# A change to a kernel

A Trainium2 kernel in raw Bass. Each change is traced through the code before it is run; then its result is given, and at the end why.

## The inputs

From the reference program:

~~~python
D_MODEL = 1024
BATCH = 1
SEQ = 256
DEPTH = 1
PLE_DIM = 256
CHUNK = 128
A_GROUPS = 8
A_GROUP_DIM = D_MODEL // A_GROUPS
A_WIDTH = A_GROUPS * A_GROUP_DIM
B_HEADS = 8
B_QK_DIM = 64
B_V_DIM = 2 * B_QK_DIM
B_QK_WIDTH = B_HEADS * 2 * B_QK_DIM
B_WIDTH = B_HEADS * B_V_DIM
Q_BLOCK = 128
ROPE_THETA = 10000.0
LN_EPS = 1e-5
RMS_EPS = 1e-5
DEEPNORM_ALPHA = (2 * DEPTH) ** 0.25
DEEPNORM_BETA = (8 * DEPTH) ** -0.25
IN_SIZES = (A_WIDTH, A_WIDTH, A_WIDTH, B_QK_WIDTH, B_QK_WIDTH, B_WIDTH, B_WIDTH, D_MODEL, D_MODEL)
IN_WIDTH = sum(IN_SIZES)
IN_OFFSETS = tuple(int(o) for o in np.cumsum(IN_SIZES)[:-1])
B_V_OFFSET = 3 * A_WIDTH + 2 * B_QK_WIDTH
MLA_HEADS = 8
MLA_Q_LORA = 256
MLA_KV_LORA = 128
MLA_NOPE = 64
MLA_ROPE = 32
MLA_V = 64
MLA_QK = MLA_NOPE + MLA_ROPE
MLA_WIDTH = MLA_HEADS * MLA_V
FOX_HEADS = 8
FOX_HEAD_DIM = 64
FOX_WIDTH = FOX_HEADS * FOX_HEAD_DIM
IN_COLS = MLA_Q_LORA + MLA_KV_LORA + MLA_ROPE + 3 * FOX_WIDTH + FOX_HEADS + 2 * D_MODEL
def setup_inputs(seed=0):
    out = dict(first_inputs(seed))
    for name, value in second_inputs(seed + 1).items():
        if name != "x":
            out[name + "_2"] = value
    return out
def setup_inputs(seed=0):
    import zlib
    import numpy as np
    out = dict(_drawn_inputs(seed))
    spreads = {}
    factors = {'a_ln_g': 5.131,
     'a_ln_b': 5.83,
     'a_b_s': 2.785,
     'b_lam_k1': 8.0,
     'b_lam_q2': 8.0,
     'b_subln_g': 6.486,
     'g_mix_norm_2': 3.579,
     'g_q_lat_2': 8.0,
     'g_kv_lat_2': 6.692,
     'g_final_2': 7.84,
     'g_ffn_norm_2': 2.908}
    for name, (base, spread) in spreads.items():
        noise = np.random.default_rng([zlib.crc32(name.encode()), seed]).standard_normal(out[name].shape)
        drawn = base * np.exp(spread * noise) if base else spread * noise
        out[name] = __import__('jax').numpy.asarray(drawn.astype(out[name].dtype))
    for name, factor in factors.items():
        out[name] = (out[name] * factor).astype(out[name].dtype)
    return out
~~~

## The kernel

This version passes the check below. Parts that the changes do not touch are left out, as marked.

~~~python
from contextlib import ExitStack
import concourse.bass as bass
from concourse import mybir
F32 = mybir.dt.float32
I32 = mybir.dt.int32
F32R = mybir.dt.float32r
ALU = mybir.AluOpType
ACT = mybir.ActivationFunctionType
AX = mybir.AxisListType
NS = 6
NH = 6
NE = 15
# ... lines 13 to 18 left out
class Waits:
    def __init__(self, e):
        self.e, self.met = e, {}
    def wait_ge(self, sem, v):
        if self.met.get(sem.name, 0) < v:
            self.met[sem.name] = v
            self.e.wait_ge(sem, v)
class Events:
    def __init__(self, sem, names=()):
        self.sem, self.n, self.at = sem, 0, {}
# ... lines 29 to 32 left out
        self.at[name] = self.n
        return self.n
class Side:
# ... lines 36 to 40 left out
    def step(self, n):
        while self.jobs and n:
            n -= 1
            if next(self.jobs[0], self) is self:
# ... lines 45 to 50 left out
def two_blocks(nc, D, out):
    ctx = ExitStack()
    with ctx:
        def sem(name):
            return ctx.enter_context(nc.semaphore(name))
# ... lines 56 to 58 left out
        def place(name, shape, dt=F32, at=None):
# ... lines 60 to 62 left out
            off = pos[0] if at is None else at
            if at is None:
# ... lines 65 to 84 left out
        ring = place("ring", [128, NS, 2048])
        hl = place("hl", [128, NH, 1024], F32R)
        rlo = place("rlo", [128, NS, 2048], F32R, at=X0)
# ... lines 88 to 98 left out
        macc = place("macc", [128, 2, 512])
# ... lines 100 to 135 left out
        def half(c):
            return slice(512 * c, 512 * c + 512)
# ... lines 138 to 158 left out
        cond, nlam, subg = st[:, 8:16], st[:, 1:2], brd[:, 256:384]
# ... lines 160 to 166 left out
        loads, pieces, blocks, mods, once = [], [], {}, {}, {}
# ... lines 168 to 175 left out
        def slot(i):
            return ring[:, i % NS, :]
        def in_slot(buf, i):
            return buf[:, i % NS, :]
        def add_pieces(name, i, width, nk, view):
            for q in range(nk // 2):
                blocks.setdefault(name, []).append(len(pieces))
                raw, low = (view(in_slot(buf, i))[:, 2 * q:2 * q + 2, :] for buf in (ring, rlo))
                pieces.append((i, raw, width, low))
        def add_weights(name, W, a, k0, width=512):
            i = load("weights", (slice(0, 4 * width), 4, kn(W, a, a + width)[:, k0:k0 + 4]))
            add_pieces(name, i, width, 4, lambda s: s[:, 0:4 * width].rearrange("p (k n) -> p k n", k=4))
        for name in ("q0 q1 k0 k1 v0 v1 za0 m0 za1 ua0 m1 ua1 va0 m2 va1 aln zb0 ws zb1 m3 gb0 gb1 m6 ga0 ga1 m7 "
# ... lines 189 to 191 left out
            if kind == "m":
                c = int(name[1:])
                mods[c] = [load("mod", (slice(0, 2048), 4, kn(D["w_mod"], 512 * c, 512 * c + 512)[:, k0:k0 + 4]))
                           for k0 in (0, 4)]
            elif kind in FIRST:
                for k0 in (0, 4):
                    add_weights(name, WI, 512 * (FIRST[kind] + int(c)), k0)
            elif name in SECOND:
                for k0 in (0, 4):
                    add_weights(name, W2, SECOND[name], k0)
            elif kind in ("om", "of"):
                add_weights(name, D[WIDE[kind]], 512 * int(c), 0)
            elif kind in WIDE:
                for k0 in (0, 4):
                    add_weights(name, D[WIDE[kind]], 512 * int(c), k0)
# ... lines 207 to 220 left out
            elif name == "c0":
                for k0 in (0, 4):
                    i = load("weights", (slice(0, 416), -4, kn(W2, 0, 416)[:, k0:k0 + 4]),
                             (slice(416, 424), -4, kn(W2, 1952, 1960)[:, k0:k0 + 4]))
# ... lines 225 to 228 left out
        slot_sem = [sem(f"slot{j}") for j in range(NS)]
        slot_at, slot_n = [], [0] * NS
        for i, (_, parts) in enumerate(loads):
            slot_n[i % NS] += 16 * len(parts)
            slot_at.append(slot_n[i % NS])
        last_piece = {i: g for g, (i, *_) in enumerate(pieces)}
        order = [name for name in blocks]
        nloads, npieces = len(loads), len(pieces)
        BEHIND = (("bb0 bb1", 4), ("wo0 wo1", 4), ("c0", 4),)
        run_of, steps_of, pe_at, begun, used = {}, {}, {}, {}, {}
        for name in order:
            names, lag = next((r for r in BEHIND if name in r[0].split()), (name, 0))
            names = names.split()
            run_of[name] = names[0]
            if name == names[0]:
                ps = [g for q in names for g in blocks[q]]
                steps_of[name] = []
                for s in range(len(ps) + lag):
                    t = sum(len(v) for v in steps_of.values())
                    halves = [(ps[s], 0)] if s < len(ps) else []
                    halves += [(ps[s - lag], 1)] if s >= lag else []
                    for g, m in halves:
                        pe_at[(g, m)] = len(pe_at) + 1
                        (used if m else begun)[g] = t
                    steps_of[name].append((t, halves))
        names_of = {lead: [q for q in order if run_of[q] == lead] for lead in steps_of}
        block_of = {g: (name, n) for name in order for n, g in enumerate(blocks[name])}
# ... lines 256 to 259 left out
        def hi_of(g):
            return hl[:, g % NH, 0:2 * pieces[g][2]].rearrange("p (k n) -> p k n", k=2)
        place2 = [(len(loads) + q) % NS for q in range(NS)] + [11, 12, 6, 7, 8, 9, *range(13, NE), 10]
# ... lines 263 to 276 left out
                         (("g", 0), ("g", 1), ("u", 0), ("u", 1))):
                load2((w, E + q), 8, pk(D["w_exp_gate_2" if w == "g" else "w_exp_up_2"][E + q], 8))
            if E == 0:
                load2("sd", 2, kn(D["w_sh_down_2"], 0, 1024))
            else:
                downs(E - 2)
        downs(62)
        slot2_sem = [sem(f"slotb{j}") for j in range(NE)]
        def slot2(name):
            a = place_at[place2[at2[name] % NE]]
            return slots_all[:, a:a + 2048]
        def here2(name):
            i = at2[name]
            return slot2_sem[i % NE], 16 * (i // NE + 1)
        def both_slots(e_, k):
            a, b = (place_at[place2[at2[(w, e_)] % NE]] for w in "gu")
            v = slots_all[:, a + 256 * k:a + 256 * k + 256]
            return bass.AP(v.tensor, v.offset, [list(v.ap[0]), [b - a, 2], [1, 256]])
        consts_in, x_in, gb_in, gfin_in = (sem(n) for n in ("consts_in", "x_in", "gb_in", "gfin_in"))
        first_in = sem("first_in")
# ... lines 297 to 303 stand in the diff
        ws_set, va_n, ya_set, yb_set, hn_a, hn_v = (sem(n) for n in ("ws_set", "va_n", "ya_set", "yb_set", "hn_a", "hn_v"))
        vln_v, vln_a, p_hi, p_lo, merged, merged2 = (sem(n) for n in ("vln_v", "vln_a", "p_hi", "p_lo", "merged", "merged2"))
        ln_v, ln_a, x2_set, sq_a, rt_v, rt_a, xn_set, h_lo = (sem(n) for n in (
            "ln_v", "ln_a", "x2_set", "sq_a", "rt_v", "rt_a", "xn_set", "h_lo"))
        lat_v, lat_a, lat_set, roped2, fz_v, fz_a, lf_set, fx_set = (sem(n) for n in (
            "lat_v", "lat_a", "lat_set", "roped2", "fz_v", "fz_a", "lf_set", "fx_set"))
        r2_set, sq2_a, rt2_v, rt2_a, xp_v, xp_a = (sem(n) for n in ("r2_set", "sq2_a", "rt2_v", "rt2_a", "xp_v", "xp_a"))
        sel_set, gt_set, rk_set, cnt_set, silu_a, sh_v, pick, gate_set, sh_pe, comb, th_g, two_set = (sem(n) for n in (
            "sel_set", "gt_set", "rk_set", "cnt_set", "silu_a", "sh_v", "pick", "gate_set", "sh_pe", "comb", "th_g", "two_set"))
        fin_v, fin_a, root_v, root_a, res_v = (sem(n) for n in ("fin_v", "fin_a", "root_v", "root_a", "res_v"))
        ov_w, ov_pe, ov_act, ov_dve = (sem(n) for n in ("ov_w", "ov_pe", "ov_act", "ov_dve"))
        BY_DVE = ("ple", "ba", "bb", "wo", "om", "of", "wp")
        SHARED = ("c0", "fq", "fk", "fv")
        ev_a, ev_v = Events(sem("ev_a")), Events(sem("ev_v"))
        for lead in steps_of:
            for name, m in ((name, m) for m in range(2) for name in names_of[lead]):
                dve = name.rstrip("01") in BY_DVE or (name in SHARED and m == 0)
                (ev_v if dve else ev_a).add((name, m))
        def evacuated(name, m):
            ev = ev_v if (name, m) in ev_v.at else ev_a
            return ev.sem, ev.at[(name, m)]
        pe_aux, aux_a, aux_v, aux_p = (Events(sem(n)) for n in ("pe_aux", "aux_a", "aux_v", "aux_p"))
        aux_names, bank_no, last_in, was_in = [], {}, {}, {}
        def aux(name, by, at=None):
            pe_aux.add(name)
            {"v": aux_v, "a": aux_a, "p": aux_p}[by].add(name)
            bank_no[name] = at if at is not None else 4 + len(aux_names) % 4
            was_in[name] = last_in.get(bank_no[name])
            last_in[bank_no[name]] = name
            aux_names.append(name)
        def read(name):
            ev = next(q for q in (aux_v, aux_a, aux_p) if name in q.at)
            return ev.sem, ev.at[name]
        MOD_IN, MOD_SUM = {}, {}
        SUM_AT = {}
        for c in mods:
            n = next(n for n, name in enumerate(order) if pieces[blocks[name][-1]][0] > mods[c][1])
            MOD_IN.setdefault(order[n], []).append(c)
            n += 2
            at = SUM_AT.get(c, order[n] if n < len(order) else "end")
            MOD_SUM.setdefault(at, []).append(c)
# ... lines 345 to 350 stand in the diff
            if 1 <= s < 9:
                aux(("t", s - 1), "a")
            if s >= 2:
                aux(("o", s - 2), "v")
        def aux_pair(n0, s):
            if s < 4:
                aux(("s2", n0 + s, 0), "a"), aux(("s2", n0 + s, 1), "a")
            if 1 <= s < 5:
                aux(("t2", n0 + s - 1, 0), "v"), aux(("t2", n0 + s - 1, 1), "a")
            if s >= 2:
                aux(("o2", n0 + s - 2), "v")
        def aux_turn(name, by, groups=(0, 4)):
            for n, (j0, m) in enumerate((j0, m) for j0 in groups for m in range(2)):
                aux((name, m, j0), by[n % len(by)])
        def aux_tokens(name, m, by):
            for j0 in (0, 4):
                aux((name, m, j0), by)
        BY_TOKENS = ("mT", "hT",)
        def turn_order(name, groups):
            if name in BY_TOKENS:
# ... lines 371 to 376 left out
        for name in order:
            if name == run_of[name]:
                for c in (c for q in names_of[name] for c in MOD_SUM.get(q, ())):
                    aux(("mod", c), "v")
            for s in HEADS_IN.get(name, ()):
# ... lines 382 to 389 left out
            for n0, s in (q for v in PAIRS_IN.get(name, ()) for q in v):
# ... lines 391 to 414 left out
        for c in MOD_SUM.get("end", ()):
            aux(("mod", c), "v")
        aux_dense = len(aux_names)
        experts = iter(range(10 ** 6))
        def aux_x(name, by):
            aux(name, by, next(experts) % 4)
# ... lines 421 to 453 left out
            for j0, m in turn_order(name, groups):
                th.add((name, m, j0))
        for i in range(NP):
            th.add(("d", i, 0)), th.add(("d", i, 1))
        PAIR_TO = {"yaT": (L1, 0), "ybT": (L0, 0), "mT": (L1, 0), "hT": (L0, 0), "omT": (L1, 0), "ofT": (L1, 4),
                   "mT2": (L0, 0)}
        def pair_of(name, m, j0, q):
            L, k0 = PAIR_TO[name]
            return L[:, q, k0 + j0:k0 + j0 + 4, tok(m)]
        def stats_at(n):
            return 16 + 16 * (n % 3)
        consts = (
            (posi[:, :], D["pos"]), (invf[:, :], row("k_invf", 48)), (cols[:, :], D["cols"]), (brd[:, :], row("small", 456)),
            (ident[:, :], D["k_mats"][:, 0]), (mneg[:, :], D["k_mats"][:, 3]), (tri[:, :], D["k_mats"][:, 1]),
            (stri[:, :], D["k_mats"][:, 2]), (iota[:, :], D["k_iota"]),
        )
        loads2_of = list(at2)
        def freed_by(i):
            kind = loads[i][0]
            if kind == "weights":
                return used[last_piece[i]] + 1
            if kind == "mod":
                c = next(q for q in mods if i in mods[q])
                before = before_mod.get(c)
                return begun[blocks["k0"][0] if before is None else
                             next(blocks[name][0] for name in MOD_SUM if before in MOD_SUM[name])]
            after = {"aln": "zb0", "wsT": "zb1", "pT": "pg0", "ln": "wo1", "qup": "fv", "kvup": "fv"}[kind]
            return used[blocks[after][-1]] + 1
        ready_with, at_piece = [], 0
        for t, halves in (step for v in steps_of.values() for step in v):
            first = at_piece
            while at_piece < npieces and (at_piece < NH or used[at_piece - NH] < t) and all(
                    freed_by(q) <= t for q in range(pieces[at_piece][0] - NS + 1)):
                at_piece += 1
            assert all(g < at_piece for g, m in halves), t
            ready_with.append(range(first, at_piece))
        wg_, wu_, wd_ = (ring2[:, q, :] for q in range(3))
        wgk_, wuk_ = (v.rearrange("p (k n) -> p k n", k=8) for v in (wg_, wu_))
        wdk_ = wd_.rearrange("p (k n) -> p k n", k=2)
        def over(body):
            def f(e):
                many = e.value_load(cnt[0:1, 0:1], min_val=0, max_val=256)
                with e.If(many > CAP):
                    body(e)
            return f
        def ov_sync(e):
            with e.Fori(0, 64) as i:
                e.wait_ge(ov_pe, i * 4 + 1)
                e.dma_start(wg_.rearrange("p (k n) -> p k n", k=8), D["w_exp_gate_2"][bass.ds(i, 1)]
                            .rearrange("e (p k) n -> p (e k) n", k=8)).then_inc(ov_w, 16)
                e.dma_start(wu_.rearrange("p (k n) -> p k n", k=8), D["w_exp_up_2"][bass.ds(i, 1)]
                            .rearrange("e (p k) n -> p (e k) n", k=8)).then_inc(ov_w, 16)
                e.dma_start(wdk_, D["w_exp_down_2"][bass.ds(i, 1)]
                            .rearrange("e (k p) n -> p (e k) n", p=128)).then_inc(ov_w, 16)
            e.wait_ge(ov_pe, 4 * 64 + 1)
        def ov_tensor(e):
            e.sem_inc(ov_pe, 1)
            with e.Fori(0, 64) as i:
# ... lines 512 to 533 left out
        def ov_scalar(e):
            with e.Fori(0, 64) as i:
                for m in range(2):
                    e.wait_ge(ov_pe, i * 4 + 2 + m)
                    e.activation(sh_[:, m, 0:256], PS[m][:, 0:256], ACT.Silu).then_inc(ov_act, 1)
                e.wait_ge(ov_pe, i * 4 + 4)
                e.activation(sh_[:, :, 512:768], PS[2][:, :].rearrange("p (m n) -> p m n", m=2), ACT.Copy)\
                 .then_inc(ov_act, 1)
        def ov_vector(e):
            with e.Fori(0, 64) as i:
                for m in range(2):
                    e.wait_ge(ov_act, i * 3 + 1 + m)
                    e.scalar_tensor_tensor(out=sh_[:, m, 256:512], in0=PS[m][:, 256:512],
                                           scalar=GTV[:, m, bass.ds(i, 1)], in1=sh_[:, m, 0:256],
                                           op0=ALU.mult, op1=ALU.mult).then_inc(ov_dve, 1)
            e.wait_ge(ov_pe, 4 * 64 + 1)
        block = ctx.enter_context(nc.Block())
        @block.sync
        def _(e):
            w = Waits(e)
            def freed(i):
                kind = loads[i][0]
                if kind == "weights":
# ... lines 557 to 563 stand in the diff
                    w.wait_ge(x2_set, 4)
                elif kind == "pT":
                    w.wait_ge(p_hi, 1)
                    w.wait_ge(p_lo, 1)
                else:
                    name = {"wsT": ("sa", 1, 1), "qup": ("qu", 1, 1), "kvup": ("kv", 1, 1)}[kind]
                    w.wait_ge(pe_aux.sem, pe_aux.at[name])
            for i, (kind, parts) in enumerate(loads):
                if i >= NS:
                    freed(i - NS)
                if i == 0:
                    src = parts[0][2]
                    def part_of_x(q):
                        e.dma_start(XTF[:, 2 * q:2 * q + 2, :], D["xT"][:, 2 * q:2 * q + 2]).then_inc(xt_in[q], 16)
                    for q, s in enumerate((first_in, slot_sem[0])):
                        part_of_x(q)
                        e.dma_start(slot(0)[:, 1024 * q:1024 * q + 1024].rearrange("p (a b) -> p a b", a=2),
                                    src[:, 2 * q:2 * q + 2]).then_inc(s, 16)
                    part_of_x(2)
                    part_of_x(3)
                    continue
                for cols_, rows, src in parts:
                    dst = slot(i)[:, cols_]
                    if rows > 0:
                        dst = dst.rearrange("p (a b) -> p a b", a=rows)
                    elif rows < 0:
                        dst = slot(i)[:, 0:4 * 424].rearrange("p (k n) -> p k n", k=4)[:, :, cols_]
                    e.dma_start(dst, src).then_inc(slot_sem[i % NS], 16)
            for i, (k, src) in enumerate(loads2):
                j = place2[i % NE]
                if i >= NE:
                    name = loads2_of[i - NE]
                    if name == "router":
                        w.wait_ge(pe_aux.sem, pe_aux.at["router"])
                    elif name in ("sg", "su"):
                        w.wait_ge(pe_aux.sem, pe_aux.at[("sh", 1)])
                    elif name == "sd":
                        w.wait_ge(sh_pe, 1)
                    elif name[0] == "d":
                        w.wait_ge(pe_aux.sem, pe_aux.at[("d", name[1] // 2, 1)])
                    else:
                        w.wait_ge(pe_aux.sem, pe_aux.at[("gu", name[1] // 2)])
                elif j < 6:
                    freed(max(q for q in range(nloads) if q % NS == j))
                elif j < 9:
                    w.wait_ge(pe_w, both(max(g for g in range(npieces) if g % NH in (2 * j - 12, 2 * j - 11))))
                elif j in (11, 12):
                    w.wait_ge(pe_w, both(blocks["om1"][-1]))
                else:
                    w.wait_ge(pe_w, 2 * npieces)
                    if j > 12:
                        w.wait_ge(*evacuated("wp1", 1))
                        w.wait_ge(sq2_a, 4)
                        w.wait_ge(*read(("mod", 11)))
                dst = slot2(loads2_of[i])[:, 0:k * src.shape[2]].rearrange("p (a b) -> p a b", a=k)
                e.dma_start(dst, src).then_inc(slot2_sem[i % NE], 16)
            for j in range(NE):
                w.wait_ge(slot2_sem[j], 16 * ((len(loads2) - 1 - j) // NE + 1))
            w.wait_ge(comb, 2 * NP)
            w.wait_ge(aux_v.sem, aux_v.n)
            w.wait_ge(aux_a.sem, aux_a.n)
            w.wait_ge(cnt_set, 1)
            over(ov_sync)(e)
            for m in range(2):
                w.wait_ge(res_v, 2 * m + 1)
                e.dma_start(out[tok(m), half(0)], fb[:, m, half(0)]).then_inc(outs[0], 16)
        @block.gpsimd
        def _(e):
# ... lines 632 to 650 stand in the diff
                    w.wait_ge(slot_sem[i % NS], slot_at[i])
                    v = slot(i)[:, 0:1024].rearrange("p (g t) -> p g t", g=8)
                    e.affine_select(out=v, in_=v, compare_op=ALU.is_ge, fill=0.0, base=0, pattern=[[0, 8], [1, 128]],
                                    channel_multiplier=-1).then_inc(ws_set, 1)
                if name == "gb1":
                    w.wait_ge(ya_set, 2)
                    e.dma_start(B(0), D["x"]).then_inc(x_in, 16)
                if name == "bb0":
                    w.wait_ge(yb_set, 2)
# ... lines 660 to 667 stand in the diff
                if i >= 2:
                    w.wait_ge(pe_aux.sem, pe_aux.at[("p", i - 2)])
                for r in range(2):
                    s = slice(64 * r, 64 * r + 64)
                    x = e.tensor_copy(two[s, i % 2, :].rearrange("p (e c) -> p e c", e=2),
                                      spread(ident[s, 64 * r + 2 * i:64 * r + 2 * i + 2], 64))
                x.then_inc(two_set, 1)
            w.wait_ge(pe_aux.sem, pe_aux.at[("g", NP // 4 - 1, 7)])
            e.dma_start(gfin[:, :], row("g_final_2", 1024)).then_inc(gfin_in, 16)
        @block.tensor
        def _(e):
            w = Waits(e)
            def mm(o, l, r, start, stop):
                return e.matmul(o, l, r, start=start, stop=stop)
            def tr(o, i):
                n = i.shape[0]
                return e.transpose(o, i, ident[0:n, 0:n])
            def take(name):
                if was_in_bank(name):
                    w.wait_ge(*read(was_in_bank(name)))
                return bank(name)
            def taken(x):
                x.then_inc(pe_aux.sem, 1)
# ... lines 691 to 700 left out
                        b = take((name, m, j0))
                        ready(m, j0)
                        for j in range(4):
                            x = tr(b[0:width, 128 * j:128 * j + 128], src(m, j0 + j))
                        taken(x)
            def turn_tokens(name, m, src, ready):
                for j0 in (0, 4):
                    b = take((name, m, j0))
                    ready(m, j0)
                    for j in range(4):
                        x = tr(b[:, 128 * j:128 * j + 128], src(m, j0 + j))
                    taken(x)
            def spread_tokens(name, m, src, diag, ready):
                for j0 in (0, 4):
                    b = take((name, m, j0))
                    ready(m, j0)
                    for j in range(4):
                        x = mm(b[:, 128 * j:128 * j + 128], src(m, j0 + j), diag(m), True, True)
                    taken(x)
            def mod_sum(c):
# ... lines 721 to 727 stand in the diff
                elif kind in (0, 1):
                    for f in range(4):
                        x = mm(b[:, f:f + 1], acc[:, 128 * f:128 * f + 128], ones[:, 0:1], True, True)
                else:
                    for k in range(8):
                        x = mm(b[64 * h:64 * h + 64, k:k + 1], acc.rearrange("p (q k) -> p k q", k=8)[:, k, :],
                               ones[:, 0:1], True, True)
                taken(x)
            def between(name, n):
                if n < len(HEADS_IN.get(name, ())):
                    head(HEADS_IN[name][n])
                for n0, s in PAIRS_IN[name][n] if name in PAIRS_IN else ():
                    pair(n0, s, 96 if n0 else 66, V2 if n0 else FV)
            def project(lead, L, ready, at={}):
                for name in names_of[lead]:
                    for c in MOD_SUM.get(name, ()):
                        mod_sum(c)
                four = len(blocks[lead]) == 4
                for s, (_, halves) in enumerate(steps_of[lead]):
                    for g, m in halves:
                        w.wait_ge(hi, g + 1)
                        w.wait_ge(lo, g + 1)
                        hi_g, lo_g = hi_of(g), pieces[g][3]
                        name, n = block_of[g]
                        o = PS[bank_of[name] + m][:, 0:pieces[g][2]]
                        if n == 0 and two_before[name]:
                            w.wait_ge(*evacuated(two_before[name], m))
                        for k in range(2):
# ... lines 756 to 759 left out
                            x = mm(o, L[:, 0, kk, tok(m)], lo_g[:, k, :], False, kk == 2 * len(blocks[name]) - 1)
                        x.then_inc(pe_w, 1)
# ... lines 762 to 831 left out
            for name in ("q0", "q1", "k0", "k1", "v0"):
# ... lines 833 to 839 left out
            wsT = slot(once["wsT"])[:, 0:1024].rearrange("p (g t) -> p g t", g=8)
# ... lines 841 to 881 left out
            def latents_up():
                iq, ikv = once["qup"], once["kvup"]
                wq = slot(iq)[:, 0:1536].rearrange("p (k n) -> p k n", k=2)
                wkv = slot(ikv)[:, 0:1024]
                wait_read(("lT", 0), ("lT", 1))
                for c in range(2):
                    for m in range(2):
                        b = take(("qu", c, m))
                        w.wait_ge(slot_sem[iq % NS], slot_at[iq])
# ... lines 891 to 893 left out
                for c in range(2):
                    for m in range(2):
                        b = take(("kv", c, m))
                        w.wait_ge(slot_sem[ikv % NS], slot_at[ikv])
                        taken(mm(b[:, :], LT[:, 2, tok(m)], wkv[:, half(c)], True, True))
# ... lines 899 to 921 left out
            for c in MOD_SUM.get("end", ()):
# ... lines 923 to 1009 left out
            def combine(i, m, last):
                wait_read(("p", i), ("d", i, 0), ("d", i, 1))
                for c in range(2):
                    for q in range(2):
                        x = mm(PS[4 + 2 * m + c][:, :], ppt[:, i % 4, tok(m)], yy[:, q, half(c)], False, last and q == 1)
                x.then_inc(comb, 1)
            def shared_down():
                wait_read(("sT", 0), ("sT", 1))
                w.wait_ge(*here2("sd"))
                for c in range(2):
                    for m in range(2):
                        for j in range(2):
                            x = mm(PS[4 + 2 * m + c][:, :], sh_[:, m, 512 + 128 * j:640 + 128 * j], wsd[:, j, half(c)],
# ... lines 1023 to 1067 left out
        def _(e):
            w = Waits(e)
            side = Side()
            def act(o, i, f, **kw):
                return e.activation(o, i, f, **kw)
            def done(name, m):
                w.wait_ge(pe_w, pe_at[(blocks[name][-1], m)])
            def aux_done(name):
                w.wait_ge(pe_aux.sem, pe_aux.at[name])
            def keep(name, dst, f, pre=None):
                for m in range(2):
                    if (name, m) in ev_a.at:
# ... lines 1080 to 1082 left out
                        act(dst(m), PS[bank_of[name] + m][:, 0:pieces[blocks[name][0]][2]], f).then_inc(ev_a.sem, 1)
            def set_up():
# ... lines 1085 to 1091 left out
                act(cond, cols[:, 0:8], ACT.Silu).then_inc(cond_a, 1)
# ... lines 1093 to 1118 left out
            def probs(name, n, u, st0, scale, before):
                w.wait_ge(maxed, n)
                if before:
                    aux_done(before)
                b = bank(name)
                E = ex[:, name[1] % 3, u]
                for qt in range(2):
                    W = 128 * (qt + 1)
                    x = act(E[:, 128 * qt:128 * qt + W], b[:, 128 * qt:128 * qt + W], ACT.Exp,
                            bias=st[:, st0 + 4 + 2 * qt + u:st0 + 5 + 2 * qt + u], scale=scale,
                            accum_out=st[:, st0 + 2 * qt + u:st0 + 2 * qt + u + 1])
                x.then_inc(aux_a.sem, 1)
            def head(s):
                if s < 8:
                    for u in range(2):
                        probs(("s", s, u), 2 * s + u + 1, u, stats_at(s), 1.0, ("t", s - 3) if s >= 3 else None)
                if 1 <= s < 9:
                    h = s - 1
                    aux_done(("t", h))
                    if h >= 2:
                        aux_done(("o", h - 2))
                    act(att[:, h % 2, 0:384], bank(("t", h))[:, 0:384], ACT.Copy).then_inc(aux_a.sem, 1)
            def pair(n0, s, scale):
                n = n0 + s
                if s < 4:
                    for u in range(2):
                        probs(("s2", n, u), 16 + 2 * n + u + 1, u, stats_at(n), scale,
                              ("t2", n - 3, 1) if n >= 3 else ("t", 7))
                if 1 <= s < 5:
                    aux_done(("t2", n - 1, 1))
                    if n - 1 >= 2:
                        aux_done(("o2", n - 3))
                    act(att[:, (n - 1) % 2, 384:768], bank(("t2", n - 1, 1))[:, 0:384], ACT.Copy).then_inc(aux_a.sem, 1)
            def between(name, n):
                if n < len(HEADS_IN.get(name, ())):
# ... lines 1154 to 1162 stand in the diff
                            w.wait_ge(xt_in[g], 16)
                            act(L0[:, 0, 2 * g:2 * g + 2, :], XTF[:, 2 * g:2 * g + 2, :], ACT.Copy).then_inc(x_hi, 1)
                        w.wait_ge(*((slot_sem[i % NS], slot_at[i]) if g else (first_in, 16)))
                        if g >= NH:
                            w.wait_ge(pe_w, both(g - NH))
                        act(hi_of(g), view, ACT.Copy).then_inc(hi, 1)
                        if g > 1:
                            side.step(STEPS)
                    if n == 1 and four:
                        between(name, 0)
                    if n in at:
                        at[n]()
                if dst:
                    keep(name, dst, f, pre)
                between(name, 1 if four else 0)
            def turned(name, dst, width=128, pre=None, groups=(0, 4)):
                for j0 in groups:
                    aux_done((name, 1, j0))
                    if pre:
                        aux_done(pre)
                    act(dst[0:width, j0:j0 + 4, tok(1)],
                        bank((name, 1, j0))[0:width, :].rearrange("p (j t) -> p j t", j=4), ACT.Copy).then_inc(aux_a.sem, 1)
            def rounded(name, groups=(0, 4), tokens=(0, 1)):
                for j0 in groups:
                    for m in tokens:
                        aux_done((name, m, j0))
                        act(pair_of(name, m, j0, 0), bank((name, m, j0))[:, :].rearrange("p (j t) -> p j t", j=4),
                            ACT.Copy).then_inc(th.sem, 1)
            def into(buf, c):
                return lambda m: buf[:, m, half(c)]
            w.wait_ge(ones_set, 1)
            act(st[:, 255:256], ones[:, 0:1], ACT.Copy)
# ... lines 1195 to 1199 left out
            project("k0", into(KRAW, 0))
# ... lines 1201 to 1224 left out
            w.wait_ge(slot_sem[i % NS], slot_at[i])
            act(pL[:, 0], slot(i)[:, 0:512].rearrange("p (k t) -> p k t", k=2), ACT.Copy).then_inc(p_hi, 1)
# ... lines 1227 to 1239 left out
            def square(m, c):
                w.wait_ge(x2_set, 2 * m + c + 1)
                act(GA[:, m, half(c)], R[:, m, half(c)], ACT.Square,
# ... lines 1243 to 1246 left out
            def h_round(m, j0):
                tmp = rt[:, j0 // 4, :].rearrange("p (j t) -> p j t", j=4)
                if m == 1:
# ... lines 1250 to 1252 left out
                    for j in range(4):
                        x = act(tmp[:, j, :], bank(("hT", m, j0))[:, 128 * j:128 * j + 128], ACT.Identity,
                                scale=Am[:, j0 + j:j0 + j + 1], bias=modcol[:, 0, j0 + j:j0 + j + 1])
                    x.then_inc(aux_a.sem, 1)
                w.wait_ge(*read(("hT", m, j0)))
                act(pair_of("hT", m, j0, 0), tmp, ACT.Copy).then_inc(th.sem, 1)
# ... lines 1259 to 1279 left out
            def fox(name, buf):
                project(name)
                done(name, 1)
                act(heads(buf, 1, 66)[:, :, 0:64], PS[bank_of[name] + 1][:, :].rearrange("p (h d) -> p h d", d=64),
                    ACT.Copy).then_inc(ev_a.sem, 1)
# ... lines 1285 to 1287 left out
            act(FT, FT, ACT.Exp, scale=-1.0).then_inc(own_a, 1)
# ... lines 1289 to 1292 left out
            def middle():
                for c in range(2):
                    aux_done(("qu", c, 1))
                    act(QU[:, 1, 384 * c:384 * c + 384], bank(("qu", c, 1))[:, 0:384], ACT.Copy).then_inc(aux_a.sem, 1)
                for c in range(2):
                    aux_done(("kv", c, 1))
                    s = bank(("kv", c, 1))[:, :].rearrange("p (h d) -> p h d", d=128)
                    act(heads(KM, 1, 96)[:, 4 * c:4 * c + 4, 0:64], s[:, :, 0:64], ACT.Copy)
                    act(heads(V2, 1, 64)[:, 4 * c:4 * c + 4, :], s[:, :, 64:128], ACT.Copy).then_inc(aux_a.sem, 1)
# ... lines 1302 to 1318 left out
            for c in range(2):
                project(f"wp{c}")
                for m in range(2):
                    w.wait_ge(r2_set, 2 * c + m + 1)
                    act(B(1)[:, m, half(c)], R[:, m, half(c)], ACT.Square,
# ... lines 1324 to 1328 left out
            act(xp[:, 1, :].rearrange("p (k f) -> p f k", k=8), R[:, 1, :].rearrange("p (f k) -> p f k", k=8), ACT.Copy,
                scale=st[:, 71:72]).then_inc(xp_a, 1)
            w.wait_ge(xp_v, 1)
            for j0 in (0, 4):
                aux_done(("h3T", 1, j0))
                for j in range(4):
                    x = act(ht3[:, j0 + j, tok(1)], bank(("h3T", 1, j0))[:, 128 * j:128 * j + 128], ACT.Identity,
                            scale=Af[:, j0 + j:j0 + j + 1], bias=modcol[:, 2, j0 + j:j0 + j + 1])
# ... lines 1337 to 1341 left out
            for j0 in (0, 4):
                for m in range(2):
                    aux_done(("h3", m, j0))
                    act(h3hl[:, 0, m, 128 * j0:128 * j0 + 512], bank(("h3", m, j0))[:, :], ACT.Copy).then_inc(th.sem, 1)
            aux_done(("sh", 1))
            act(sh_[:, 1, 0:256], bank(("sh", 1))[:, 0:256], ACT.Silu).then_inc(silu_a, 1)
            for m in range(2):
                aux_done(("sT", m))
                act(sh_[:, m, 512:768], bank(("sT", m))[:, 0:256], ACT.Copy).then_inc(aux_a.sem, 1)
            aux_done("rT")
            act(rgt[:, 0, :], bank("rT")[:, 0:256], ACT.Copy).then_inc(aux_a.sem, 1)
            aux_done("gT")
            act(rgt[:, 1, :], bank("gT")[:, 0:256], ACT.Copy).then_inc(th_g, 1)
            def gathered(g):
                if g:
                    aux_done(("gu", 4 * g - 1))
                for k in range(0, 8, 2):
                    aux_done(("g", g, k))
                    act(xe[:, k, :], bank(("g", g, k))[:, :], ACT.Copy).then_inc(aux_a.sem, 1)
# ... lines 1361 to 1365 left out
            for j in range(1, NP + 1):
# ... lines 1367 to 1369 left out
                act(hh[:, 2, :], bank(("h", j - 1))[:, 0:256], ACT.Copy).then_inc(aux_a.sem, 1)
                if j < NP:
                    silu(j)
                for c in range(2):
                    aux_done(("d", j - 1, c))
                    w.wait_ge(*((comb, 2 * j - 2) if j >= 2 else (sh_pe, 1)))
                    act(yy[:, 0, half(c)], bank(("d", j - 1, c))[:, :], ACT.Copy).then_inc(th.sem, 1)
# ... lines 1377 to 1383 left out
            for m in range(2):
                for c in range(2):
                    w.wait_ge(fin_v, 2 * m + c + 1)
                    act(junk[:, m, half(c)], fb[:, m, half(c)], ACT.Square,
# ... lines 1388 to 1391 left out
            for m in range(2):
                w.wait_ge(res_v, 2 * m + 2)
                e.dma_start(out[tok(m), half(1)], fb[:, m, half(1)]).then_inc(outs[1], 16)
# ... lines 1395 to 1397 left out
        def _(e):
# ... lines 1399 to 1403 left out
            def tsc(o, a, s1, s2, op0, op1):
                return e.tensor_scalar(o, a, s1, s2, op0, op1) if op1 is not None else e.tensor_scalar(o, a, s1, None, op0)
# ... lines 1406 to 1412 left out
            def done(name, m):
                w.wait_ge(pe_w, pe_at[(blocks[name][-1], m)])
            def aux_done(name):
                w.wait_ge(pe_aux.sem, pe_aux.at[name])
# ... lines 1417 to 1534 left out
            def mod_sum(c):
                kind, h = c // 2, c % 2
                b = bank(("mod", c))
                aux_done(("mod", c))
                if kind in (2, 5):
                    o = GATES[:, 0 if kind == 2 else 1, half(h)]
# ... lines 1541 to 1549 left out
            def maxes(names, st0, scale):
                for u, name in enumerate(names):
# ... lines 1552 to 1556 left out
                    if scale != 1.0:
                        mine(x)
                        wait_mine()
                        for qt in range(2):
                            x = tsc(nms[qt], nms[qt], scale, None, ALU.mult, None)
# ... lines 1562 to 1585 left out
            def pair(n0, s, scale):
                n = n0 + s
                if s < 4:
                    st0 = stats_at(n)
                    maxes([("s2", n, u) for u in range(2)], st0, scale)
# ... lines 1591 to 1607 left out
            def between(name, n):
                if n < len(HEADS_IN.get(name, ())):
# ... lines 1610 to 1612 left out
            def project(name, evac=None, at={}):
                for q in names_of[name]:
                    for c in MOD_SUM.get(q, ()):
                        mod_sum(c)
                four = len(blocks[name]) == 4
                for n, (t, _) in enumerate(steps_of[name]):
                    for g in ready_with[t]:
# ... lines 1620 to 1623 left out
                        w.wait_ge(hi, g + 1)
                        tt(pieces[g][3], pieces[g][1], hi_of(g).bitcast(F32), ALU.subtract).then_inc(lo, 1)
# ... lines 1626 to 1635 left out
            def layer_norm(lg, lb):
                i = once["aln"]
                w.wait_ge(slot_sem[i % NS], slot_at[i])
# ... lines 1639 to 1702 left out
            project("k0")
# ... lines 1704 to 1714 left out
            def va_stats(c):
                def evac(m, b):
                    w.wait_ge(*evacuated(f"va{c}", m))
                    mine(e.bn_stats(st[:, 160 + 12 * m + 6 * c:166 + 12 * m + 6 * c], VA[:, m, half(c)]))
# ... lines 1719 to 1721 left out
            ia = slot(once["aln"])
# ... lines 1723 to 1747 left out
            tt(pL[:, 1], slot(once["pT"])[:, 0:512].rearrange("p (k t) -> p k t", k=2), pL[:, 0].bitcast(F32), ALU.subtract)\
                .then_inc(p_lo, 1)
            project("pg1")
            def ple(c):
                def evac(m, b):
                    o, r = PL[:, m, half(c)], B(0)[:, m, half(c)]
# ... lines 1754 to 1760 left out
            def branch(name, c, buf, gate, total, sem_):
                def evac(m, b):
                    o = buf[:, m, half(c)]
# ... lines 1764 to 1766 left out
                    if total is not None:
                        w.wait_ge(*evacuated(name, m))
                        tt(total[:, m, half(c)], total[:, m, half(c)], o, ALU.add).then_inc(sem_, 1)
# ... lines 1770 to 1785 left out
            def wo(c, m):
                o = R[:, m, half(c)]
# ... lines 1788 to 1792 left out
            lg, lb = slot(il)[:, 0:1024], slot(il)[:, 1024:2048]
            def less_mean(m):
# ... lines 1795 to 1799 left out
                w.wait_ge(slot_sem[il % NS], slot_at[il])
# ... lines 1801 to 1804 left out
            def scale(m):
# ... lines 1806 to 1808 left out
            def scaled(m, c):
                stt(R[:, m, half(c)], XN[:, m, half(c)], st[:, 78 + m:79 + m], lb[:, half(c)], ALU.mult, ALU.add)                    .then_inc(x2_set, 1)
# ... lines 1811 to 1839 left out
            def first_rows():
# ... lines 1841 to 1844 left out
                scale(0)
                scaled(0, 0)
                scaled(0, 1)
            def second_rows():
# ... lines 1849 to 1855 left out
                scale(1)
# ... lines 1857 to 1938 left out
            for buf, name, acc, one, sg in ((FQ, "fq", 64, 65, 1.0), (FK, "fk", 65, 64, -1.0)):
                for m in range(2):
# ... lines 1941 to 1944 left out
                    x = tsc(v[:, :, acc:acc + 1], FL[:, 8 * m:8 * m + 8].unsqueeze(2), sg, None, ALU.mult, None)
# ... lines 1946 to 1971 left out
            w.wait_ge(*read(("mod", 9)))
# ... lines 1973 to 1979 left out
            def wp(c):
                def evac(m, b):
                    o, s = R[:, m, half(c)], B(1)[:, m, half(c)]
                    done(f"wp{c}", m)
                    tt(s, b, GATES[:, 0, half(c)], ALU.mult).then_inc(ev_v.sem, 1)
# ... lines 1985 to 1989 left out
            for c in MOD_SUM.get("end", ()):
                mod_sum(c)
            w.wait_ge(pe_w, 2 * npieces)
# ... lines 1993 to 2135 left out
            for j in range(1, NP + 1):
# ... lines 2137 to 2140 left out
                for c in range(2):
                    w.wait_ge(th.sem, th.at[("d", j - 1, c)])
                    tt(yy[:, 1, half(c)], bank(("d", j - 1, c))[:, :], yy[:, 0, half(c)].bitcast(F32), ALU.subtract)\
# ... lines 2144 to 2152 left out
            for m in range(2):
                for c in range(2):
                    o = fb[:, m, half(c)]
                    mine(tt(o, PS[4 + 2 * m + c][:, :], GATES[:, 1, half(c)], ALU.mult))
                    wait_mine()
                    tt(o, o, R[:, m, half(c)], ALU.add).then_inc(fin_v, 1)
            for m in range(2):
# ... lines 2160 to 2163 left out
                for c in range(2):
                    stt(fb[:, m, half(c)], fb[:, m, half(c)], st[:, 70 + m:71 + m], gfin[:, half(c)], ALU.mult, ALU.mult)\
                        .then_inc(res_v, 1)
def kernel(**inputs):
# ... lines 2168 to 2171 left out
    I = {k: np.asarray(v) for k, v in inputs.items()}
# ... lines 2173 to 2212 left out
    arr = {k: np.ascontiguousarray(v) for k, v in arr.items()}
    nc = bacc.Bacc("TRN2", target_bir_lowering=False, num_devices=1)
    D = {k: nc.dram_tensor("in_" + k, v.shape, mb.dt.from_np(v.dtype), kind="ExternalInput").ap()
         for k, v in arr.items()}
    out = nc.dram_tensor("out", (256, 1024), F32, kind="ExternalOutput").ap()
    two_blocks(nc, D, out)
    r = run(nc, [{"in_" + k: v for k, v in arr.items()}], core_ids=[0])
    return r.results[0]["out"].reshape(1, 256, 1024)
~~~

## The check

Each version is built for the chip and then run in the instruction-level simulator with its race detector on. The run must end, and the outputs must be finite and agree with the reference within bounds. A version can fail by a data race, a semaphore race, a deadlock, NaN or inf, wrong values, a read of memory that it has not written, or a refusal by the build. The simulator fills memory that was never written with NaN and refuses most reads of bytes that still belong to an earlier tile.

## Change 1, to the kernel above

~~~diff
--- before.py
+++ after.py
@@ -297,7 +297,7 @@
         xt_in = [sem(f"xt_in{q}") for q in range(4)]
         outs = [sem("outs0"), sem("outs1")]
         ones_set, x_hi, x_lo, masks_set = (sem(n) for n in ("ones_set", "x_hi", "x_lo", "masks_set"))
-        hi, lo, pe_w, mac = (sem(n) for n in ("hi", "lo", "pe_w", "mac"))
+        hi, lo, pe_w, mac, scaled_a = (sem(n) for n in ("hi", "lo", "pe_w", "mac", "scaled_a"))
         own_v, own_a = sem("own_v"), sem("own_a")
         lam_v, lam_a, cond_a, ang_v, sin_a = (sem(n) for n in ("lam_v", "lam_a", "cond_a", "ang_v", "sin_a"))
         roped, maxed, prob = (sem(n) for n in ("roped", "maxed", "prob"))
@@ -345,6 +345,8 @@
         in_turn = list(mods)
         before_mod = {c: q for q, c in zip(in_turn, in_turn[2:])}
         assert all(q % 2 == c % 2 for c, q in before_mod.items())
+        def mac_at(c, n):
+            return 11 * in_turn.index(c) + n
         def aux_head(s):
             if s < 8:
                 aux(("s", s, 0), "a"), aux(("s", s, 1), "a")
@@ -557,7 +559,7 @@
                     w.wait_ge(pe_w, both(last_piece[i]))
                 elif kind == "mod":
                     c = next(q for q in mods if i in mods[q])
-                    w.wait_ge(mac, 15 * in_turn.index(c) + 8 * mods[c].index(i) + 7)
+                    w.wait_ge(mac, mac_at(c, 8 * mods[c].index(i) + 3))
                 elif kind == "aln":
                     w.wait_ge(va_n, 2)
                 elif kind == "ln":
@@ -632,19 +634,22 @@
             w = Waits(e)
             for dst, src in consts:
                 e.dma_start(dst, src).then_inc(consts_in, 16)
-            def mod_part(c, k):
-                i, acc = mods[c][k // 4], macc[:, c % 2, :]
-                v, s, n = slot(i)[:, half(k % 4)], cond[:, k:k + 1], 15 * in_turn.index(c) + 2 * k
+            def mod_chunk(c):
+                acc = macc[:, c % 2, :]
+                v = [slot(mods[c][k // 4])[:, half(k % 4)] for k in range(8)]
+                if c in before_mod:
+                    w.wait_ge(pe_aux.sem, pe_aux.at[("mod", before_mod[c])])
+                for k in range(1, 4):
+                    w.wait_ge(scaled_a, 4 * in_turn.index(c) + k + 1)
+                    w.wait_ge(mac, mac_at(c, k - 1))
+                    e.tensor_tensor(acc, v[0] if k == 1 else acc, v[k], ALU.add).then_inc(mac, 1)
+                i = mods[c][1]
                 w.wait_ge(slot_sem[i % NS], slot_at[i])
-                if k == 0:
-                    w.wait_ge(cond_a, 1)
-                    if c in before_mod:
-                        w.wait_ge(pe_aux.sem, pe_aux.at[("mod", before_mod[c])])
-                    e.tensor_scalar(acc, v, s, None, ALU.mult).then_inc(mac, 1)
-                else:
-                    e.tensor_scalar(v, v, s, None, ALU.mult).then_inc(mac, 1)
-                    w.wait_ge(mac, n)
-                    e.tensor_tensor(acc, acc, v, ALU.add).then_inc(mac, 1)
+                w.wait_ge(cond_a, 1)
+                for k in range(4, 8):
+                    e.tensor_scalar(v[k], v[k], cond[:, k:k + 1], None, ALU.mult).then_inc(mac, 1)
+                    w.wait_ge(mac, mac_at(c, 2 * k - 4))
+                    e.tensor_tensor(acc, acc, v[k], ALU.add).then_inc(mac, 1)
             for name in order:
                 if name == "zb0":
                     i = once["wsT"]
@@ -660,8 +665,7 @@
                     e.dma_start(gbuf[:, :, :], bass.AP(D["bgate"].tensor, 0, [[0, 128], [1024, 2], [1, 1024]]))\
                      .then_inc(gb_in, 16)
                 for c in MOD_IN.get(name, ()):
-                    for k in range(8):
-                        mod_part(c, k)
+                    mod_chunk(c)
             w.wait_ge(pe_w, 2 * npieces)
             w.wait_ge(*read(("mod", 11)))
             for i in range(NP):
@@ -721,7 +725,7 @@
                 kind, h = c // 2, c % 2
                 acc = macc[:, h, :]
                 b = take(("mod", c))
-                w.wait_ge(mac, 15 * in_turn.index(c) + 15)
+                w.wait_ge(mac, mac_at(c, 11))
                 w.wait_ge(ones_set, 1)
                 if kind in (2, 5):
                     x = mm(b[:, :], ones[:, :], acc, True, True)
@@ -1154,9 +1158,18 @@
                     head(HEADS_IN[name][n])
                 for n0, s in PAIRS_IN[name][n] if name in PAIRS_IN else ():
                     pair(n0, s, 1.0 / (96.0 ** 0.5) if n0 else 0.125)
+            def mod_products(c, k):
+                i, v = mods[c][0], slot(mods[c][0])[:, half(k)]
+                w.wait_ge(slot_sem[i % NS], slot_at[i])
+                act(v, v, ACT.Copy, scale=cond[:, k:k + 1]).then_inc(scaled_a, 1)
             def project(name, dst=None, f=ACT.Copy, pre=None, at={}):
                 four = len(blocks[name]) == 4
+                chunks = [c for q in names_of[name] for c in MOD_IN.get(q, ())]
+                spans = min(4, len(steps_of[name]))
                 for n, (t, _) in enumerate(steps_of[name]):
+                    for c in chunks:
+                        for k in range(4 * n // spans, 4 * (n + 1) // spans if n < spans else 0):
+                            mod_products(c, k)
                     for g in ready_with[t]:
                         i, view, *_ = pieces[g]
                         if g < 4:
~~~

### Trace

1. The diff, hunk by hunk.
 - Semaphore `scaled_a` is added.
 - `mac_at(c, n)` gives 11 `mac` counts per chunk instead of 15.
 - Sync's `freed` for "mod" loads waits on `mac_at(c, 3)` for the first load and `mac_at(c, 11)` for the second.
 - GpSimd's `mod_part` becomes `mod_chunk`. It no longer scales k=0..3; it adds v[0..3] once they are scaled, then scales and adds k=4..7 in `macc`.
 - The GpSimd caller makes one call per chunk.
 - Tensor's `mod_sum` waits for `mac_at(c, 11)`.
 - Scalar gains `mod_products`, which scales ring slots in place with `cond` and is spread over the steps of `project`.

2. The `mac` count. For k=1,2,3 one add each gives 1, 2, 3. For k=4 the `tensor_scalar` makes 4, the wait is `2 * k - 4` = 4, and the add makes 5. k=5 gives 6 and 7, k=6 gives 8 and 9, k=7 waits for 10 and makes 11. `mod_sum` waits for 11 and the second load's `freed` for 8 + 3 = 11. The first load's `freed` waits for 3, the add that reads v[3]. All agree. Chunk index 2 starts at 22, so its first load is freed at 25 and its second at 33.

3. The `scaled_a` count. Four per chunk, so chunk index 2 goes 8 to 12. The add at k waits for `4 * 2 + k + 1`: 10, 11, 12. At k=1 both v[0] and v[1] must be scaled. That agrees, and the GpSimd read of slot bytes follows Scalar's write, which itself follows `slot_sem`.

4. Operands. `act(v, v, ACT.Copy, scale=cond[:, k:k + 1])` is an SBUF-to-SBUF activation with a `[128,1]` scale, which the Trainium skill's ScalarE page allows. The GpSimd adds touch SBUF only. Legal.

5. Is `cond` finished when Scalar reads it? It is written by `act(cond, cols[:, 0:8], ACT.Silu).then_inc(cond_a, 1)` on the same engine, and `mod_products` has no `cond_a` wait. The Trainium skill's VectorE page warns that a ScalarE result used as the next op's `scale` can be read stale without a semaphore. Here the first products stand in za1, 24 pieces after the start of q0 if every earlier block has four. Scalar has waited there on `w.wait_ge(pe_w, both(g - NH))`, whose matmuls waited on Scalar's own `hi`, and ScalarE is strict FIFO. So an early `cond` is covered. Where `set_up` is issued is in left-out lines; this remains a minor doubt.

6. The new dependency is that a mod slot is now freed only after Scalar issues four products, and Scalar itself waits on loads. Can Scalar wait on a load that needs the slot before it has issued the products? The planner's `freed_by` for "mod" still returns `begun[...]` of an earlier block, with no term for the step at which Scalar issues products. The load order must be traced.

7. Loads from the names: q0 0,1; q1 2,3; k0 4,5; k1 6,7; v0 8,9; v1 10,11; za0 12,13; m0 14,15; za1 16,17; ua0 18,19; m1 20,21; ua1 22,23; va0 24,25; m2 26,27; va1 28,29; aln 30; zb0 31,32. `aln` is one load: `once["aln"]` is one index, waited for and freed as one slot. Each weights block listed here has two loads of two pieces, so four pieces and, with lag 0, four steps. `MOD_IN` is the first block whose last load exceeds the chunk's second: m0 in za1, m1 in ua1, m2 in va1.

8. How far ahead does Scalar go? The planner admits piece g at step T when `used[at_piece - NH] < t`, so g - 6 <= T - 1, which is g <= T + 5, provided the `freed_by` terms hold. In `project`, step n issues product k=n (`spans` is 4), then the pieces of `ready_with[t]`, each preceded by a wait on `slot_sem`.

9. m0, with za1's first step called t. Load 20 reuses the slot of 14, load 21 that of 15. The first piece from a load after them is ua1's, load 22, piece t+8, admitted at step t+3. At n=3 product k=3 is issued before the piece loop, so all four products are out. GpSimd can finish `mac` 11 from load 15, load 20 and 21 go out, then 22. This chunk gets through with no margin.

10. m1, with t now ua1's first step. Load 26 reuses the slot of 20; the first piece behind 26 and 27 is va1's, load 28, piece t+8, again step t+3. The same result holds.

11. m2, with t now va1's first step. Load 32 reuses the slot of 26. Load 32 is zb0's second load, since only va1 (28,29), aln (30) and zb0's first (31) lie between. Its pieces are t+6 and t+7: va1 holds t..t+3 and zb0 t+4..t+7. Piece t+6 passes the first test when used[t] = t < T, so at T = t+1.

12. Does `freed_by` delay it? The range is `range(32 - 6 + 1)`, so loads up to 26. Load 25 is va0's last: used is t-1, plus 1 is t, satisfied. Load 26 is "mod", c=2, `before_mod[2]` = 0, and chunk 0 is summed two blocks after za1, in ua1 (`SUM_AT` is empty), whose `begun` lies well below t. Satisfied. So `ready_with[t+1]` contains t+6 and the assertion is untouched.

13. Run Scalar in va1. n=0: product k=0, `scaled_a` 9, then pieces up to t+5. n=1: product k=1, `scaled_a` 10, then piece t+6: `w.wait_ge(*((slot_sem[i % NS], slot_at[i]) ...))` for load 32, slot 2. Sync reaches load 32 through `freed(26)`, which waits `mac` >= 22 + 3 = 25. GpSimd makes the k=1 add (`mac` 23), then waits `scaled_a` >= 11. That needs product k=2, which Scalar issues at n=2, behind its present wait.

14. Can anything break the cycle? `mac` is incremented only by GpSimd in `mod_chunk`, in order, and the k=4..7 instructions stand behind the k=2 wait. `scaled_a` is incremented only by `mod_products`. Load 32 has no other source. Scalar waits on Sync, Sync on GpSimd, GpSimd on Scalar. The cycle is closed.

15. Remaining places: `mod_sum` and the `before_mod` wait are consistent in count. Nothing in steps 2 to 4 fails earlier, and the `cond` doubt in step 5 is only possible, whereas the cycle holds on every schedule. The build does not plan these raw waits beyond the assertion, which passes. The forecast is a hang in va1, at product k=2 of the third mod chunk.

Verdict before the run: it deadlocks (chance of passing: 4 in 100).

### Result

The version deadlocked.

~~~text
DeadlockException: Deadlock detected!
simulate(): machine quiescent with 45 timeline(s) still parked — deadlock:
  core 0 I-170: parked on SemWait { wait: SyncWait { sync_type: semaphore, id: 139, ant_name: Some("mac"), wait_mode: sem_ge_imm, wait_value: Some(25), wait_reg: None }, receive_overhead_ns: 0 }
  core 0 I-1897: parked on SemWait { wait: SyncWait { sync_type: semaphore, id: 209, ant_name: Some("aux_a"), wait_mode: sem_ge_imm, wait_value: Some(16), wait_reg: None }, receive_overhead_ns: 29 }
  core 0 I-6309: parked on SemWait { wait: SyncWait { sync_type: semaphore, id: 102, ant_name: Some("slot2"), wait_mode: sem_ge_imm, wait_value: Some(96), wait_reg: None }, receive_overhead_ns: 4 }
  core 0 I-706: parked on SemWait { wait: SyncWait { sync_type: semaphore, id: 140, ant_name: Some("scaled_a"), wait_mode: sem_ge_imm, wait_value: Some(11), wait_reg: None }, receive_overhead_ns: 8 }
[cut]
~~~

## Trying a fix

Steps 13 and 14 found it: `mac` 25 is `freed(26)`, `slot2` 96 is load 32, `scaled_a` 11 is product k=2. The uncut lines fit; the message is cut. All four products must precede the piece waits, at a step that `freed_by` also respects.

~~~diff
--- before.py
+++ after.py
@@ -348,4 +348,5 @@
         def mac_at(c, n):
             return 11 * in_turn.index(c) + n
+        products_at = {c: begun[blocks[name][0]] for name in MOD_IN for c in MOD_IN[name]}
         def aux_head(s):
             if s < 8:
@@ -478,6 +479,6 @@
                 c = next(q for q in mods if i in mods[q])
                 before = before_mod.get(c)
-                return begun[blocks["k0"][0] if before is None else
-                             next(blocks[name][0] for name in MOD_SUM if before in MOD_SUM[name])]
+                return max(products_at[c], begun[blocks["k0"][0] if before is None else
+                                                 next(blocks[name][0] for name in MOD_SUM if before in MOD_SUM[name])])
             after = {"aln": "zb0", "wsT": "zb1", "pT": "pg0", "ln": "wo1", "qup": "fv", "kvup": "fv"}[kind]
             return used[blocks[after][-1]] + 1
@@ -1165,9 +1166,7 @@
             def project(name, dst=None, f=ACT.Copy, pre=None, at={}):
                 four = len(blocks[name]) == 4
-                chunks = [c for q in names_of[name] for c in MOD_IN.get(q, ())]
-                spans = min(4, len(steps_of[name]))
                 for n, (t, _) in enumerate(steps_of[name]):
-                    for c in chunks:
-                        for k in range(4 * n // spans, 4 * (n + 1) // spans if n < spans else 0):
+                    for c in (c for c in mods if products_at[c] == t):
+                        for k in range(4):
                             mod_products(c, k)
                     for g in ready_with[t]:
~~~

At va1's first step Scalar issues products 0 to 3 before any piece wait, so GpSimd reaches `mac` 25 and load 32 can start. The planner now holds back any piece behind a mod slot until its products are issued, and no such piece is needed sooner, so the assertion should stand. Counts stay at 4 and 11 per chunk. What remains is a fault in left-out later blocks, or the unguarded `cond` read; both look unlikely. Chance of passing: 84 in 100.

The patched version passed the check.

The pass confirms that the cycle is gone; the patched version was not run on a chip. It cures the fault by issuing each chunk's four products together at its block's first step, and gives up their spread over up to four steps, though by steps 9 and 10 chunks 0 and 1 get through with it. So "All four products must precede the piece waits" asks too much: they must precede only the first wait that needs the load reusing their slot. The `max` in `freed_by` delays nothing for the printed third chunk, and no run tested it alone. The forecast's view of left-out blocks was a guess.

## Why change 1 failed

The rule comes from the code: an engine must not wait for a load when that load, or one that Sync issues before it, needs a slot whose release depends on work that the engine issues later. Before the change GpSimd made every product and every add of a chunk in `macc` itself, so freeing a mod slot needed no later product from Scalar, and Scalar's piece wait could be met. A chip would hang too (not run): these are ordinary semaphore waits in the instruction streams.

The trace in hindsight. The trace's forecast was right: steps 11 to 14 decided it.

Step 5 has two slips. "24 pieces after the start of q0" is wrong: seven blocks precede za1 (q0 to za0), so it is 28. "Warns that a ScalarE result used as the next op's `scale`" widens the page, which measured a ScalarE accumulator output. The conclusion there rested on the left-out `set_up` call. Step 11's "only va1 (28,29), aln (30) and zb0's first (31) lie between" leaves out load 27, the second load of m2; its conclusion stands.

The runs settle the cycle. The patched version still has `scale=cond[:, k:k + 1]` with no `cond_a` wait in `mod_products`; its simulator pass does not show what a chip would do with that read.

To carry over. When work moves onto an engine that also waits for ring loads, compare the step at which it issues that work with the first step at which it waits for the load reusing the slot or for any load that Sync issues after that one, for every chunk, since a neighbour that takes a ring load but adds no pieces (`aln`) can shorten the distance.
